# A change to a kernel

A Trainium2 kernel in raw Bass. Each change is traced through the code before it is run; then its result is given, and at the end why.

## The inputs

From the reference program:

~~~python
D_MODEL = 1024
BATCH = 1
SEQ = 2048
DEPTH = 1
POOL_WINDOWS = (2, 4, 8, 16)
POOL_GROUPS = 4
POOL_GROUP_DIM = D_MODEL // 8
POOL_WIDTH = POOL_GROUPS * POOL_GROUP_DIM
HEAD_DIM = 64
ATT_PATTERNS = ((128, 1), (512, 4), (2048, 16))
HEADS_PER_GROUP = 4
N_ATT_HEADS = HEADS_PER_GROUP * len(ATT_PATTERNS)
ATT_WIDTH = N_ATT_HEADS * HEAD_DIM
ATT_OUT_WIDTH = HEADS_PER_GROUP * HEAD_DIM
ALIBI_MAX_BIAS = 8.0
ATT_BLOCK = 128
IN_WIDTH = POOL_WIDTH + 3 * ATT_WIDTH + 2 * D_MODEL
N_EXPERT_GROUPS = 4
EXPERTS_PER_GROUP = 8
N_EXPERTS = N_EXPERT_GROUPS * EXPERTS_PER_GROUP
EXPERT_TOPK = 2
D_EXPERT = D_MODEL // 2
MOE_BLOCK = 128
RMS_EPS = 1e-6
kernel_name = 'hybrid_pool_dilated_attn_hmoe_block'
_drawn_inputs = setup_inputs
def setup_inputs(seed: int = 0) -> dict:
    key = jax.random.key(seed)
    ks = jax.random.split(key, 24)
    f32 = jnp.float32
    L, D = DEPTH, D_MODEL
    def nrm(k, shape, scale):
        return jax.random.normal(k, shape, f32) * scale
    return {
        'x': nrm(ks[0], (BATCH, SEQ, D), 1.0),
        'c': nrm(ks[1], (BATCH, D), 1.0),
        'w_ada': nrm(ks[2], (L, D, 6 * D), 0.5 * D ** -0.5),
        'b_ada': nrm(ks[3], (L, 6 * D), 0.02),
        'g_pre_mix': 1.0 + nrm(ks[4], (L, D), 0.02),
        'g_post_mix': 1.0 + nrm(ks[5], (L, D), 0.02),
        'g_pre_ffn': 1.0 + nrm(ks[6], (L, D), 0.02),
        'g_post_ffn': 1.0 + nrm(ks[7], (L, D), 0.02),
        'w_in': nrm(ks[8], (L, D, IN_WIDTH), D ** -0.5),
        'w_pool_group': nrm(ks[9], (L, POOL_GROUPS, POOL_GROUP_DIM, POOL_GROUP_DIM), POOL_GROUP_DIM ** -0.5),
        'pool_scale': 1.0 + nrm(ks[10], (L, POOL_WIDTH), 0.02),
        'w_branch_pool': nrm(ks[11], (L, POOL_WIDTH, D), POOL_WIDTH ** -0.5),
        'w_branch_att': nrm(ks[12], (L, ATT_OUT_WIDTH, D), ATT_OUT_WIDTH ** -0.5),
        'w_out': nrm(ks[13], (L, D, D), D ** -0.5),
        'w_group_router': nrm(ks[14], (L, D, N_EXPERT_GROUPS), D ** -0.5),
        'b_group_router': nrm(ks[15], (L, N_EXPERT_GROUPS), 0.01),
        'w_expert_router': nrm(ks[16], (L, D, N_EXPERTS), D ** -0.5),
        'b_expert_router': nrm(ks[17], (L, N_EXPERTS), 0.01),
        'w_exp_gate': nrm(ks[18], (L, N_EXPERTS, D, D_EXPERT), D ** -0.5),
        'w_exp_up': nrm(ks[19], (L, N_EXPERTS, D, D_EXPERT), D ** -0.5),
        'w_exp_down': nrm(ks[20], (L, N_EXPERTS, D_EXPERT, D), D_EXPERT ** -0.5),
    }
def setup_inputs(seed=0):
    import zlib
    import numpy as np
    out = dict(_drawn_inputs(seed))
    spreads = {}
    factors = {'g_post_ffn': 8.0, 'b_group_router': 4.119, 'b_expert_router': 3.374}
    for name, (base, spread) in spreads.items():
        noise = np.random.default_rng([zlib.crc32(name.encode()), seed]).standard_normal(out[name].shape)
        drawn = base * np.exp(spread * noise) if base else spread * noise
        out[name] = jnp.asarray(drawn.astype(out[name].dtype))
    for name, factor in factors.items():
        out[name] = (out[name] * factor).astype(out[name].dtype)
    return out
~~~

## The kernel

This version passes the check below. Parts that the changes do not touch are left out, as marked.

~~~python
from contextlib import ExitStack
import concourse.bass as bass
from concourse import mybir
P = 128
D = 1024
SEQ = 2048
KD = D // P
TILES = SEQ // P
TG = SEQ // 512
POOL_WINDOWS = (2, 4, 8, 16)
POOL_TILES = len(POOL_WINDOWS)
HEADS = 12
HPG = 4
DILATIONS = (1, 4, 16)
# ... lines 15 to 21 left out
NB = 64
SUM_TILES = 20
NR = EG + NE
# ... lines 25 to 35 left out
ds = bass.ds
class Chain:
    def __init__(self, eng, sem):
        self.eng, self.sem, self.at, self.n = eng, sem, 0, 0
    def link(self, ins):
        self.n += 1
        ins.then_inc(self.sem, 1)
        self.eng.wait_ge(self.sem, self.at + self.n)
    def turn(self, at):
        self.at, self.n = at, 0
# ... lines 46 to 55 left out
        return self.sems[-1]
    def clear(self):
        self.nc.clear_and_free_semaphores(self.sems)
        self.nc.all_engine_barrier()
def project(nc, x, c, g_pre_mix, ident, w_in, w_ada, h_hi, h_lo, proj, b_ada, gains, mod_dram, y_sum, w_branch_pool, w_branch_att, w_out,
            branch_cut, out_cut, first_qk):
# ... lines 62 to 67 stand in the diff
        w_rest = s.sb("w_rest", [P, 4 * D])
        cut = s.sb("cut", [P, 2, CUT])
        cut_loaded = [s.sem(f"cut_loaded{i}") for i in range(CUT_RAW)]
        cut_hi_ready, cut_lo_ready, cut_stored = (s.sem(n) for n in ("cut_hi_ready", "cut_lo_ready", "cut_stored"))
        ones = s.sb("ones", [P, 1])
        rest_loaded, rest_used, ones_ready, bias_loaded, row_summed, row_added, gain_loaded, mod_ready, mod_stored, zeroed, sum_zeroed = (
# ... lines 74 to 79 left out
        sums = first_qk
        inv = s.sb("inv", [P, 16])
        psum = s.ps("psum", [P, 2, TG, 512])
# ... lines 83 to 90 left out
        acc = sums[:, :, :].rearrange("p a t -> p (a t)")
        act_c, ccol, cexp = s.sb("act_c", [P, KD]), s.sb("ccol", [P, KD]), s.sb("cexp", [P, KD])
        ada_rows, ada_cols = s.sb("rows", [3 * KD, P]), s.sb("cols", [P, 3 * KD])
        shift, scale = s.sb("shift", [P, KD]), s.sb("scale", [P, KD])
# ... lines 95 to 97 left out
        chunk_loaded = [s.sem(f"chunk_loaded{r}") for r in range(RING)]
        x_loaded = [s.sem(f"x_loaded{i}") for i in range(XBUF)]
        (exp_ready, acc_zero, chunk_used, eps_ready, cols_turned, mod_summed, mod_taken, squared, rooted, recips,
         even_scaled, odd_scaled, turned, h_ready, h_hi_ready, h_lo_ready) = (s.sem(n) for n in (
             "exp_ready", "acc_zero", "chunk_used", "eps_ready", "cols_turned", "mod_summed", "mod_taken", "squared",
             "rooted", "recips", "even_scaled", "odd_scaled", "turned", "h_ready", "h_hi_ready", "h_lo_ready"))
        PAIRS = IN_TILES // 2
        LATER = (KP_MIX + KD) * D // CUT
        assert LATER <= 4 * (PAIRS - CUT_PAIR) and SUM_TILES == 4 * (PAIRS - ZERO_PAIR) and ADA_PAIR + KD < ROW_PAIR
        mod_row = w_rest[0:1, :]
# ... lines 108 to 120 stand in the diff
        def x_landed(eng, t):
            eng.wait_ge(x_loaded[t % XBUF], 16 * (t // XBUF + 1))
        def h_of(g):
            return sums[:, g % 2, :].rearrange("p (k c) -> p k c", c=WIDE)
        def group(t, g):
            return t[:, :, ds(g * WIDE, WIDE)]
        def turn_bank(step):
            return psum[:, 1, 2 + step % 2, :].rearrange("p (k c) -> p k c", c=WIDE)
# ... lines 129 to 133 left out
        def later_cut(n, part):
            t, cols = n * CUT // D, ds(n * CUT % D, CUT)
            return branch_cut[part, ds(t * P, P), cols] if t < KP_MIX else out_cut[part, ds((t - KP_MIX) * P, P), cols]
        def later_of(j):
            return [n for n in range(4 * (j - CUT_PAIR), 4 * (j - CUT_PAIR) + 4) if 0 <= n < LATER]
        def later_raw(n):
            return w_rest[:, ds((n % CUT_RAW) * CUT, CUT)]
        with nc.Block() as block:
            @block.sync
            def _(sp):
# ... lines 144 to 153 left out
                def load_x(t):
                    sp.dma_start(x_tile(t), x[0, ds(t * P, P), :]).then_inc(x_loaded[t % XBUF], 16)
                ada = w_ada[0].rearrange("(p k) n -> p k n", k=KD)
                sp.dma_start(ccol[:, :], c.rearrange("b (p k) -> (b p) k", k=KD)).then_inc(c_loaded, 16)
                for k in range(KD):
# ... lines 159 to 172 stand in the diff
                    if t >= XBUF:
                        sp.wait_ge(turned, QUARTERS * ((t - XBUF) // G + 1))
                    load_x(t)
                def pair_of_tiles(j):
                    for u in range(2):
# ... lines 178 to 181 left out
                for j in range(1, PAIRS):
                    pair_of_tiles(j)
                    if 0 <= j - ADA_PAIR < KD:
                        sp.wait_ge(rest_used, j - ADA_PAIR + 1)
                        sp.dma_start(w_rest[:, :], ada[:, j - ADA_PAIR, 2 * D:6 * D]).then_inc(rest_loaded, 16)
# ... lines 187 to 216 left out
            def _(act):
# ... lines 218 to 221 left out
                def mean_square(t):
                    x_landed(act, t)
                    if t:
                        act.wait_ge(squared, t)
                    nc.scalar.activation(sq, x_tile(t), ACT.Square, accum_out=ms[:, t:t + 1]).then_inc(squared, 1)
                    act.wait_ge(squared, t + 1)
                    nc.scalar.activation(root[:, t:t + 1], ms[:, t:t + 1], ACT.Sqrt, scale=1.0 / D,
                                         bias=eps[:, 0:1]).then_inc(rooted, 1)
# ... lines 230 to 238 stand in the diff
                        for t in range(2 * g + 4, 2 * g + 6):
                            mean_square(t)
                    act.wait_ge(h_ready, QUARTERS * (g + 1))
                    nc.scalar.activation(group(h_hi, g), h_of(g), ACT.Copy).then_inc(h_hi_ready, 1)
                    if g + 2 < GROUPS:
                        t = 2 * g + 5
                        act.wait_ge(recips, t + 1)
                        nc.scalar.activation(x_tile(t), x_tile(t), ACT.Copy, scale=rstd[:, t:t + 1]).then_inc(odd_scaled, 1)
                for j in range(1, PAIRS):
                    for u in range(2):
                        weight_high(j, u)
                    for n in later_of(j):
# ... lines 251 to 255 left out
                        for part in range(2):
                            act.dma_start(later_cut(n, part), cut[:, part, :]).then_inc(cut_stored, 16)
# ... lines 258 to 269 left out
            def _(pe):
                for u in range(2):
                    pe.sem_inc(summed[u], TG)
                def three(u, tg, k):
                    tok = ds(tg * 512, 512)
                    bank = psum[:, u, tg, :]
# ... lines 276 to 278 left out
                def pair_of_tiles(j):
                    for u in range(2):
                        pe.wait_ge(lo_ready[u], j + 1)
                        for tg in range(TG):
                            pe.wait_ge(taken[u], TG * j + tg + 1)
                            for k in range(KD):
                                mm = three(u, tg, k)
                            mm.then_inc(summed[u], 1)
                def turn(step):
                    g, q = divmod(step, QUARTERS)
                    if q == 0:
                        pe.wait_ge(even_scaled, 4 if g < 2 else g + 3)
                        if g >= 2:
                            pe.wait_ge(odd_scaled, g - 1)
                    if step >= 2:
                        pe.wait_ge(h_ready, step - 1)
                    for k in range(2):
                        for m in range(G):
                            tr = pe.transpose(turn_bank(step)[:, k, ds(m * P, P)], x_tile(G * g + m)[:, ds((2 * q + k) * P, P)],
                                              ident[:, :])
                    tr.then_inc(turned, 1)
                def first_pair(u, tg, first, last):
                    pe.wait_ge(lo_ready[u], 1)
                    pe.wait_ge(h_lo_ready, 2 * tg + 2)
                    for k in range(KD):
                        mm = three(u, tg, k)
                        for step in range(first + (last - first) * k // KD, first + (last - first) * (k + 1) // KD):
                            turn(step)
# ... lines 307 to 318 stand in the diff
                first_pair(0, 1, 18, 22)
                first_pair(1, 1, 22, 26)
                first_pair(0, 2, 26, 32)
                first_pair(0, 3, 32, 32)
                pe.wait_ge(h_ready, QUARTERS * GROUPS)
                first_pair(1, 2, 32, 32)
# ... lines 325 to 329 left out
                for n in range(8):
# ... lines 331 to 334 left out
                    pe.matmul(psum[0:1, 0, n % TG, :], ones[:, :], acc[:, ds(n * 512, 512)], start=True, stop=True).then_inc(row_summed, 1)
# ... lines 336 to 339 left out
            def _(dve):
                chain = Chain(dve, steps)
                dve.memset(ones[:, :], 1.0).then_inc(ones_ready, 1)
                for u in range(2):
                    dve.sem_inc(taken[u], TG)
                for t in range(15):
                    last = dve.memset(inv[:, t:t + 1], 1.0 / (t + 1))
                chain.link(last)
                dve.memset(mod_acc, 0.0).then_inc(acc_zero, 1)
                dve.wait_ge(exp_ready, 1)
                chain.link(dve.tensor_scalar(cexp[:, :], cexp[:, :], 1.0, None, ALU.add))
# ... lines 351 to 362 stand in the diff
                def scale_x(t):
                    dve.wait_ge(recips, t + 1)
                    x_landed(dve, t)
                    dve.tensor_scalar(x_tile(t), x_tile(t), rstd[:, t:t + 1], None, ALU.mult).then_inc(even_scaled, 1)
# ... lines 367 to 384 stand in the diff
                    for q in range(QUARTERS):
# ... lines 386 to 391 stand in the diff
                            ins = dve.tensor_scalar(h_of(g)[:, k, :], turn_bank(step)[:, n, :], scale[:, k:k + 1], shift[:, k:k + 1],
                                                    ALU.mult, ALU.add)
                        ins.then_inc(h_ready, 1)
                    if g + 2 < GROUPS:
                        reciprocal(2 * g + 4)
# ... lines 397 to 399 left out
                def take(j, u, dilation):
                    view = out[:, u, :].rearrange("p (r m) -> p m r", r=dilation)
                    per = 512 // dilation
                    for tg in range(TG):
                        dve.wait_ge(summed[u], TG * j + TG + tg + 1)
                        ins = dve.tensor_copy(view[:, ds(tg * per, per), :],
                                              psum[:, u, tg, :].rearrange("p (m r) -> p m r", r=dilation))
                        ins.then_inc(taken[u], 1)
                for j in range(POOL_TILES // 2):
                    for u in range(2):
# ... lines 410 to 416 left out
                        while reach < window:
                            new = sums[:, reach.bit_length() % 2, :]
# ... lines 419 to 422 left out
                        chain.link(dve.tensor_tensor(now[:, :head], now[:, :head], inv[:, :head], ALU.mult))
                        chain.link(dve.tensor_tensor(chan[:, :head], now[:, :head], chan[:, :head], ALU.subtract))
                        chain.link(dve.scalar_tensor_tensor(out=chan[:, head:], in0=now[:, head:], scalar=1.0 / window,
                                                            in1=chan[:, head:], op0=ALU.mult, op1=ALU.subtract))
                        dve.sem_inc(tile_done[u], 1)
                first = POOL_TILES // 2
                dve.memset(acc, 0.0).then_inc(rest_used, 1)
                for j in range(first, PAIRS):
# ... lines 431 to 433 left out
                    for u in range(2):
                        dve.wait_ge(stored[u], 16 * j)
                        take(j, u, DILATIONS[(j - first) % len(DILATIONS)] if j < FIRST_GATE else 1)
# ... lines 437 to 439 left out
                        if u == 0 and 0 <= k < KD:
                            dve.wait_ge(rest_loaded, 16 * k + 16)
                            dve.wait_ge(rest_used, k + 1)
                            dve.scalar_tensor_tensor(out=acc, in0=w_rest[:, :], scalar=act_c[:, k:k + 1], in1=acc,
                                                     op0=ALU.mult, op1=ALU.add).then_inc(rest_used, 1)
                        if u == 0 and j == ROW_PAIR:
                            dve.wait_ge(gain_loaded, 16 * len(gains))
                            dve.scalar_tensor_tensor(out=mod_of(2), in0=mod_of(2), scalar=1.0, in1=gain_of(1),
                                                     op0=ALU.add, op1=ALU.mult).then_inc(mod_ready, 1)
                            dve.tensor_tensor(mod_of(0), mod_of(0), gain_of(0), ALU.mult).then_inc(mod_ready, 1)
                            dve.tensor_tensor(mod_of(3), mod_of(3), gain_of(2), ALU.mult).then_inc(mod_ready, 1)
                    if j == ROW_PAIR - 1:
                        dve.wait_ge(bias_loaded, 16)
                        for n in range(8):
                            cols = ds(n * 512, 512)
                            dve.wait_ge(row_summed, n + 1)
                            dve.tensor_tensor(mod_row[:, cols], psum[0:1, 0, n % TG, :], mod_row[:, cols], ALU.add).then_inc(row_added, 1)
# ... lines 457 to 471 left out
def attend(nc, proj, ident, att, branch_cut, w_pool_group, pool_scale, wb_hi, wb_lo, wg, scale, pooled,
           w_group_router, w_expert_router, b_group_router, b_expert_router, wr, rbias, first_qk):
    units = []
    for g, dilation in enumerate(DILATIONS):
        blocks_of_residue = TILES // dilation
        width = P if blocks_of_residue == 1 else 2 * P
        step = 512 // width
        for pair in range(PAIRS_OF_GROUP):
            for b in range(0, TILES, step):
                units.append((g, pair, b, step, width))
# ... lines 482 to 488 left out
    with ExitStack() as ctx:
# ... lines 490 to 516 left out
        def copy_turn(eng, copy, turn, a, dst):
            eng.wait_ge(turned[a], turn + 1)
# ... lines 519 to 531 left out
        with nc.Block() as block:
            @block.sync
            def _(sp):
# ... lines 535 to 545 left out
                sp.dma_start(scale[:, :], pool_scale[0].rearrange("(g p) -> p g", p=P),
# ... lines 547 to 552 left out
                for n, (g, pair, b, step, width) in enumerate(units):
# ... lines 554 to 559 left out
                    if width == P:
                        dst = rows[b:b + step, 0, :, ds(2 * pair * ROW, 2 * ROW)].rearrange("r i f -> i r f")
                    else:
                        dst = rows[b // per, b % per:b % per + step, :, ds(2 * pair * ROW, 2 * ROW)].rearrange("n i f -> i n f")
                    sp.wait_ge(res_ready, n + 1)
                    sp.dma_start(dst, res[:, n % RES, 0:step, :, :].rearrange("p b a f -> p b (a f)")).then_inc(stored[n % RES], 16)
# ... lines 566 to 570 left out
            def _(pool):
# ... lines 572 to 585 left out
                for q in range(6):
# ... lines 587 to 589 left out
                    for a in range(2):
# ... lines 591 to 594 left out
                        pool.tensor_scalar(bias[:, q % 2, a, 0:w], src[:, :], -slope, None, ALU.mult).then_inc(bias_ready, 1)
                    if 1 <= q <= 3:
                        for k in range(2 * q - 2, 2 * q):
                            for part, w in enumerate((wb_hi, wb_lo)):
                                pool.dma_start(w[:, k, :], branch_cut[part, ds(k * P, P), :]).then_inc(branch_loaded, 16)
            @block.tensor
            def _(pe):
                def scores(n):
                    g, pair, b, step, width = units[n]
# ... lines 604 to 608 left out
                    for m in range(step):
                        blk = b + m
                        before = max(blk - 1, 0) if width == 2 * P else blk
                        for a in range(2):
                            part = ds(64 * a, 64)
                            if width == 2 * P and blk == 0:
                                for half in range(2):
                                    mm = pe.matmul(p_score[:, n % 2, a, ds(half * P, P)], qk(q, 0)[part, 0:P],
                                                   qk(q, 1)[part, 0:P], start=True, stop=True)
                                continue
                            mm = pe.matmul(p_score[:, n % 2, a, ds(m * width, width)],
                                           qk(q, 0)[part, ds(blk * P, P)],
                                           qk(q, 1)[part, ds(before * P, width)], start=True, stop=True)
                    mm.then_inc(scored, 1)
                def turn(index, tile):
                    for a in range(2):
                        if index:
                            pe.wait_ge(copied[a], index)
                        for m in range(4):
                            tr = pe.transpose(p_turn[:, a, ds(m * P, P)], tile(a, m), ident[:, :])
                        tr.then_inc(turned[a], 1)
                def turn_v(n):
                    q = pair_of[n]
                    if n in v_half_at:
                        pe.wait_ge(v_loaded[q % 2], 16 * (q // 2 + 1))
                        turn(turn_of[n] - 1, lambda a, m: v_raw[:, q % 2, ds((8 * v_half_at[n] + 4 * a + m) * P, P)])
                def turn_probs(n):
                    pe.wait_ge(exped, n + 1)
                    turn(turn_of[n], lambda a, m: prob[:, n % 2, a, ds(m * P, P)])
                def weigh(n):
                    g, pair, b, step, width = units[n]
# ... lines 640 to 645 left out
                    for a in range(2):
                        for m in range(step):
                            for half in range(halves):
                                blk = max(b + m + half + 1 - halves, 0)
                                mm = pe.matmul(p_out[:, n % 2, ds((m * 2 + a) * 64, 64)],
                                               probT[:, n % 2, a, ds((m * halves + half) * P, P)],
                                               v[:, q % 2, blk, ds(64 * a, 64)], start=(half == 0), stop=(half == halves - 1))
                    mm.then_inc(weighed, 1)
# ... lines 654 to 664 left out
            def _(act):
                def exps(n):
                    step, width = units[n][3:]
# ... lines 668 to 670 left out
                    for a in range(2):
                        for m in range(step):
# ... lines 673 to 688 left out
            def _(dve):
                def soft(n):
                    g, pair, b, step, width = units[n]
# ... lines 692 to 698 left out
                    first = width == P or b % (TILES // DILATIONS[g]) == 0
                    for a in range(2):
                        dve.scalar_tensor_tensor(out=score[:, n % 2, a, :], in0=p_score[:, n % 2, a, :], scalar=64 ** -0.5,
                                                 in1=bias[:, q % 2, a, ds(0 if first else 256, 512)],
                                                 op0=ALU.mult, op1=ALU.add).then_inc(biased, 1)
                    dve.wait_ge(biased, 2 * n + 2)
                    top = res[:, n % RES, 0:step, :, 64].rearrange("p b a -> p a b")
# ... lines 706 to 708 left out
                    dve.tensor_scalar(neg[:, n % 2, :, 0:step], top, -1.0, None, ALU.mult).then_inc(negated, 1)
                def take(n):
                    step = units[n][3]
                    dve.wait_ge(weighed, n + 1)
                    dve.tensor_copy(res[:, n % RES, 0:step, :, 0:64],
                                    p_out[:, n % 2, 0:step * P].rearrange("p (b a f) -> p b a f", a=2, f=64)
# ... lines 715 to 734 left out
    pe.matmul(bank, m_hi, w_hi, start=(k == 0), stop=False)
    pe.matmul(bank, m_hi, w_lo, start=False, stop=False)
    return pe.matmul(bank, m_lo, w_hi, start=False, stop=(k == KD - 1))
def merge(nc, proj, att, ident, w_hi, w_lo, wg, scale, pooled, z_hi, z_lo, out_cut, wo_hi, wo_lo, merged, y):
# ... lines 739 to 745 left out
    with ExitStack() as ctx:
# ... lines 747 to 751 left out
        part = s.sb("part", [P, 2, 3, HPG])
# ... lines 753 to 756 left out
        psum = s.ps("psum", [P, 4, 512])
# ... lines 758 to 770 left out
        y_bank = lambda turn: psum[:, turn % BANKS, :]
# ... lines 772 to 783 left out
        with nc.Block() as block:
# ... lines 785 to 854 left out
            def _(pe):
# ... lines 856 to 863 left out
                def turn(p):
                    pe.wait_ge(o_ready, p + 1)
                    if p >= 2:
                        pe.wait_ge(o_lo_ready, p - 1)
                    for k in range(KA):
                        for i in range(2):
                            tr = pe.transpose(y[:, 1, ds((p % 2) * 512 + (2 * k + i) * P, P)], o[:, p % 2, i, ds(k * P, P)], ident[:, :])
                    tr.then_inc(o_turned, 1)
                def branch(n, index, k0, k1, in_hi, in_lo):
# ... lines 873 to 876 left out
                    for k in range(k0, k1):
# ... lines 878 to 880 left out
                        mm = pe.matmul(bank, w_lo[:, k, cols], x_hi, start=False, stop=(k == k1 - 1))
                    mm.then_inc(y_summed, 1)
                mix_pooled(0, range(KP))
                for n, phase, d in steps_of_stage():
# ... lines 885 to 888 left out
                    if phase < CHUNKS:
# ... lines 890 to 892 left out
                        if d == 2:
                            turn(2 * phase)
                        if d == 4:
                            turn(2 * phase + 1)
# ... lines 897 to 909 left out
            def _(act):
# ... lines 911 to 916 left out
                def pooled_high(c, groups):
                    for g in groups:
                        n = KP * c + g
                        act.wait_ge(z_summed, n + 1)
                        nc.scalar.activation(z_hi[:, c % 2, g, :], z_bank(n), ACT.Copy, scale=scale[:, g:g + 1]).then_inc(z_hi_ready, 1)
# ... lines 922 to 950 left out
            def _(dve):
# ... lines 952 to 955 left out
                def pooled_low(c, groups):
                    for g in groups:
                        n = KP * c + g
                        dve.wait_ge(z_hi_ready, n + 1)
                        dve.scalar_tensor_tensor(out=z_lo[:, c % 2, g, :], in0=z_bank(n), scalar=scale[:, g:g + 1],
                                                 in1=z_hi[:, c % 2, g, :], op0=ALU.mult, op1=ALU.subtract).then_inc(z_lo_ready, 1)
# ... lines 962 to 964 left out
                def add_up(p):
# ... lines 966 to 973 left out
                    chain.link(dve.tensor_tensor(part[:, :, :, :], coef[:, :, :, :], hd[:, :, :, :, 65], ALU.mult))
                    chain.link(dve.tensor_reduce(total[:, :, :], part[:, :, :, :].rearrange("p i g h -> p i h g"), AX.X, ALU.add))
                    chain.link(dve.reciprocal(total[:, :, :], total[:, :, :]))
                    chain.link(dve.tensor_tensor(coef[:, :, :, :], coef[:, :, :, :], over_groups(total), ALU.mult))
                    term = hd.rearrange(all_heads)[:, :, 0:64]
                    chain.link(dve.tensor_tensor(term, term,
                                                 coef[:, :, :, :].rearrange("p i g h -> p (i g h)").unsqueeze(2)
                                                 .to_broadcast([P, 2 * 3 * HPG, 64]), ALU.mult))
# ... lines 982 to 986 left out
                def apply_p(n):
# ... lines 988 to 990 left out
                    dve.tensor_tensor(gate, y_bank(p_turn(n)), gate, ALU.mult).then_inc(y_taken, 1)
                def apply_a(n):
# ... lines 993 to 995 left out
                    dve.tensor_tensor(gate, y_bank(a_turn(n)), gate, ALU.mult).then_inc(y_taken, 1)
# ... lines 997 to 1018 left out
def choose(dve, chain, logits, c, first, end):
    n_tiles = end - first
    tiles = ds(first, n_tiles)
# ... lines 1022 to 1025 left out
    def first_highest(out, one_hot, tmp, values, highest, n):
        iota = c["iota_e"][:, 0:n]
        chain.link(dve.tensor_tensor(tmp, values, over_experts(highest, n), ALU.is_equal))
        chain.link(dve.scalar_tensor_tensor(out=tmp, in0=tmp, scalar=-float(NE), in1=over_tiles(iota, n), op0=ALU.mult, op1=ALU.add))
# ... lines 1030 to 1036 left out
    chain.link(dve.tensor_scalar(gtmp, gtmp, MASKED, -MASKED, ALU.mult, ALU.add))
# ... lines 1038 to 1042 left out
    chain.link(dve.scalar_tensor_tensor(out=el, in0=pick[:, 0, tiles, :], scalar=-3.0 * MASKED, in1=el, op0=ALU.mult, op1=ALU.add))
    chain.link(dve.tensor_reduce(top[:, 1, tiles], el, AX.X, ALU.max))
    first_highest(sel, pick[:, 1, tiles, :], etmp, el, top[:, 1, tiles], NE)
    chain.link(dve.tensor_tensor(c["both"][:, tiles, :], pick[:, 0, tiles, :], pick[:, 1, tiles, :], ALU.add))
    for t in range(first, end):
        chain.link(dve.tensor_tensor(c["prefix"][:, t + 1, :], c["prefix"][:, t, :], c["both"][:, t, :], ALU.add))
def mix_out(nc, x, merged, pooled, z_hi, z_lo, wo_hi, wo_lo, late_hi, late_lo, y, mod_dram, ident, wr, rbias, x1_dram, h_dram, logits,
            choice):
    with ExitStack() as ctx:
# ... lines 1052 to 1073 left out
        with nc.Block() as block:
            @block.sync
            def _(sp):
# ... lines 1077 to 1081 left out
                def load_x(t):
                    if t >= 2:
                        sp.wait_ge(x1_ready, t - 1)
                    sp.dma_start(xt[:, t % 2, :], x[0, ds(t * P, P), :]).then_inc(x_loaded[t % 2], 16)
                load_x(0)
# ... lines 1087 to 1089 left out
                load_x(1)
                for t in range(2, TILES):
                    if t + 2 < TILES:
                        load_merged(t + 2)
                    load_x(t)
            @block.scalar
            def _(act):
# ... lines 1097 to 1102 left out
                def squares(src, wait, col, squared, rooted, count):
# ... lines 1104 to 1108 left out
                    nc.scalar.activation(root[:, col:col + 1], ms[:, col:col + 1], ACT.Sqrt, scale=1.0 / D,
# ... lines 1110 to 1154 left out
            def _(pe):
                def product(t, half):
# ... lines 1157 to 1161 left out
                    for k in range(KD):
                        mm = out_tile(pe, bank, z_hi, z_lo, t, wo_hi, wo_lo, late_hi, late_lo, k, cols)
                    mm.then_inc(y_half, 1)
                def turn(t):
                    pe.wait_ge(h_ready, t + 1)
                    if t >= 1:
                        pe.wait_ge(hT_ready, t)
                    for k in range(KD):
                        tr = pe.transpose(turned_h[:, ds(k * P, P)], h[:, t % 2, ds(k * P, P)], ident[:, :])
                    tr.then_inc(h_turned, 1)
                def route(t):
# ... lines 1173 to 1175 left out
                    for k in range(KD):
                        mm = pe.matmul(p_logit[:, t % 2, 0:NR], hT[:, k, :], wr[:, k, :], start=(k == 0), stop=(k == KD - 1))
                    mm.then_inc(logit_summed, 1)
                pe.sem_inc(y_half, 4)
                for t in range(1, TILES + 1):
                    if t < TILES - 1:
                        product(t + 1, 0)
                    turn(t - 1)
# ... lines 1184 to 1187 left out
            def _(dve):
                chain = Chain(dve, steps)
                def scale_y(t):
# ... lines 1191 to 1196 left out
                    dve.scalar_tensor_tensor(out=x1[:, t % 3, :], in0=y[:, t % 2, :], scalar=rstd[:, t % 2:t % 2 + 1],
                                             in1=mod[:, 0, :], op0=ALU.mult, op1=ALU.mult).then_inc(y_scaled, 1)
                def scale_h(u):
# ... lines 1200 to 1206 left out
                    dve.scalar_tensor_tensor(out=h[:, u % 2, :], in0=x1[:, u % 3, :], scalar=rstd[:, col:col + 1],
                                             in1=mod[:, 2, :], op0=ALU.mult, op1=ALU.mult).then_inc(h_scaled, 1)
# ... lines 1209 to 1240 left out
        half, kp = divmod(g, 4)
# ... lines 1242 to 1251 left out
def route(nc, logits, choice, ident, table, slot_rows, slot_place, slot_share, raw_gu, raw_d, w_gate, w_up, w_down):
    L, T2 = TILES, 2
    with ExitStack() as ctx:
# ... lines 1255 to 1257 left out
        upper, ones = s.sb("upper", [P, P]), s.sb("ones", [P, P])
# ... lines 1259 to 1264 left out
        gmax, top, pick, both, prefix = (choice[n] for n in ("gmax", "top", "pick", "both", "prefix"))
# ... lines 1266 to 1285 left out
        with nc.Block() as block:
            @block.gpsimd
            def _(pool):
# ... lines 1289 to 1295 left out
                chain.link(pool.memset(ones[:, :], 1.0))
                pool.affine_select(out=upper[:, :], in_=ones[:, :], compare_op=ALU.is_gt, fill=0.0, base=0,
# ... lines 1298 to 1300 left out
                for c in range(T2):
                    pool.wait_ge(matched, c + 1)
                    rows = is_high[:, ds(c * L, L), :]
                    pool.tensor_tensor(value[:, ds(c * L, L), 0:NB], rows, token[:, :].unsqueeze(2).to_broadcast([P, L, NB]), ALU.mult
# ... lines 1305 to 1307 left out
            def _(pe):
                pe.wait_ge(picked, 1)
                pe.wait_ge(consts, 1)
                pe.matmul(p_total[:, 0:NE], ones[:, :], prefix[:, L, :], start=True, stop=True).then_inc(ranked, 1)
                pe.matmul(p_rank[:, :], upper[:, :], both.rearrange("p t e -> p (t e)"), start=True, stop=False)
                pe.matmul(p_rank[:, :], ones[:, :], prefix[:, 0:L, :].rearrange("p t e -> p (t e)"), start=False, stop=True
                          ).then_inc(ranked, 1)
                for n in range(T2 * L):
# ... lines 1316 to 1319 left out
                    mm = pe.matmul(p_rows[:, 0:2 * NB], is_low[:, n, :], value[:, n, :], start=(n == 0), stop=(n == T2 * L - 1))
                mm.then_inc(rows_summed, 1)
                pe.wait_ge(entries_ready, 1)
                for r in range(3):
                    mm = pe.matmul(p_table[0:1, ds(r * (NB + 1), NB + 1)], entries[:, r:r + 1], ident[0:NB + 1, 0:NB + 1],
                                   start=True, stop=True)
                mm.then_inc(table_turned, 1)
# ... lines 1327 to 1332 left out
            def _(act):
# ... lines 1334 to 1337 left out
                for c in range(T2):
                    act.wait_ge(matched, c + 1)
                    for t in range(L):
                        ins = nc.scalar.activation(value[:, c * L + t, NB:2 * NB], is_high[:, c * L + t, :], ACT.Copy,
                                                   scale=share[:, c, t:t + 1])
                    ins.then_inc(shares_ready, 1)
            @block.vector
            def _(dve):
# ... lines 1346 to 1355 left out
                chain.link(tt(gsum[:, :], gsum[:, :], d[:, :], ALU.mult))
                chain.link(dve.reciprocal(share[:, 0, :], gsum[:, :]))
                chain.link(tt(share[:, 1, :], share[:, 0, :], ex[:, :], ALU.mult))
# ... lines 1359 to 1413 left out
def experts(nc, table, slot_rows, slot_place, slot_share, ident, h_dram, raw_gu, raw_d, w_gate, w_up, w_down, y_sum, x1_dram,
            gate_dram, out):
    RING = 8
    with ExitStack() as ctx:
# ... lines 1418 to 1446 left out
        y_loaded = [s.sem(f"y_loaded{i}") for i in range(RING)]
        y_stored = [s.sem(f"y_stored{i}") for i in range(RING)]
# ... lines 1449 to 1452 left out
        def y_landed(eng, t):
            eng.wait_ge(y_loaded[t % RING], 16 * (t // RING + 1))
# ... lines 1455 to 1478 left out
        with nc.Block() as block:
            @block.sync
            def _(sp):
# ... lines 1482 to 1496 left out
                def load_y(t):
                    sp.dma_start(y_tile(t), y_sum[ds(t * P, P), :]).then_inc(y_loaded[t % RING], 16)
# ... lines 1499 to 1501 left out
                for t in range(TILES):
                    sp.wait_ge(summed, t + 1)
                    sp.dma_start(out[0, ds(t * P, P), :], y_tile(t)).then_inc(y_stored[t % RING], 16)
                    if t < TILES - PARTS:
                        sp.dma_start(x1_part(t, raw_gu, raw_d), x1_dram[ds((PARTS + t) * P, P), :]).then_inc(late_loaded[t], 16)
                    if 1 <= t and t - 1 + RING < TILES:
                        sp.wait_ge(y_stored[(t - 1) % RING], 16 * ((t - 1) // RING + 1))
                        load_y(t - 1 + RING)
                for i in range(RING):
                    sp.wait_ge(y_stored[i], 16 * len(range(i, TILES, RING)))
# ... lines 1512 to 1543 left out
            def _(pe):
                pe.sem_inc(turned[1], 4)
                def turn(half, tiles, src, count):
                    pe.wait_ge(lo_taken[half], count)
                    for m in range(tiles):
                        tr = pe.transpose(p_turn[:, half, ds(m * P, P)], src(m), ident[:, :])
                    tr.then_inc(turned[half], 1)
# ... lines 1551 to 1557 left out
                def block_of(b):
                    n = entry(pe, 2, b, NE) + 1
                    def gate_up(half, kp):
                        g = 4 * half + kp
                        pe.wait_ge(lo_ready[g], n)
                        for k in range(2):
                            for m in range(2):
                                mm = three(p_gu[:, half, m, 0:H2], xT_hi[:, 2 * kp + k, :], xT_lo[:, 2 * kp + k, :],
                                           hi_gu[:, g, m, k, :], lo_gu[:, g, m, k, :], kp + k == 0, kp == 3 and k == 1)
                        mm.then_inc(used[g], 1)
                    def down(k):
                        pe.wait_ge(lo_ready[GU + k], n)
                        for half in range(2):
                            cols = ds(half * 512, 512)
                            mm = three(p_y[:, half, :], hT_hi[:, k, :], hT_lo[:, k, :], hi_d[:, k, cols], lo_d[:, k, cols],
                                       k == 0, k == KE - 1)
                        mm.then_inc(used[GU + k], 1)
# ... lines 1575 to 1603 left out
            def _(act):
# ... lines 1605 to 1610 left out
                def block_of(b):
# ... lines 1612 to 1634 left out
                    nc.scalar.activation(ys[:, :], p_y[:, :, :].rearrange("p a c -> p (a c)"), ACT.Copy,
                                         scale=slot_share[:, ds(b, 1)]).then_inc(y_ready, 1)
# ... lines 1637 to 1655 left out
            def _(dve):
# ... lines 1657 to 1704 left out
                for t in range(TILES):
# ... lines 1706 to 1708 left out
                    dve.scalar_tensor_tensor(out=y_tile(t), in0=y_tile(t), scalar=rstd[:, t:t + 1],
                                             in1=mod[:, :], op0=ALU.mult, op1=ALU.mult).then_inc(scaled, 1)
                    add(t)
def build(nc, x, c, w_ada, b_ada, g_pre_mix, g_post_mix, g_pre_ffn, g_post_ffn, w_in, w_pool_group, pool_scale,
# ... lines 1713 to 1725 left out
    with ExitStack() as ctx:
# ... lines 1727 to 1731 left out
        first_qk = ahead.enter_context(nc.sbuf_tensor("first_qk", [P, 2, SEQ], F32, side="right"))
# ... lines 1733 to 1740 left out
        with ExitStack() as mixed:
# ... lines 1742 to 1744 left out
            wg, scale = mid("wg", [P, POOL_TILES, P]), mid("pool_scale", [P, POOL_TILES])
# ... lines 1746 to 1784 left out
~~~

## The check

Each version is built for the chip and then run in the instruction-level simulator with its race detector on. The run must end, and the outputs must be finite and agree with the reference within bounds. A version can fail by a data race, a semaphore race, a deadlock, NaN or inf, wrong values, a read of memory that it has not written, or a refusal by the build. The simulator fills memory that was never written with NaN and refuses most reads of bytes that still belong to an earlier tile.

## Change 1, to the kernel above

~~~diff
--- before.py
+++ after.py
@@ -62,6 +62,7 @@
     COLS, RING, XBUF, G = 2 * D, 3, 8, 2
     GROUPS, QUARTERS, WIDE = TILES // G, 4, G * P
     FIRST_GATE = GATE_TILE // 2
+    X_FIRST, HALF = 3, KD // 2
     assert IN_TILES // 2 - FIRST_GATE == KD
     with ExitStack() as ctx:
         s = Scope(nc, ctx, "proj")
@@ -108,13 +109,13 @@
         zero = w_rest[:, ds(2 * D, D)]
         mod_of = lambda m: w_rest[0:1, ds(m * D, D)]
         gain_of = lambda m: acc[0:1, ds(m * D, D)]
-        mod_acc = sums[:, 0, :]
-        mod_cols = psum[:, 0, 2, 0:2 * KD]
+        mod_acc = sums[:, 1, :]
+        mod_cols = lambda half, m: psum[:, 0, 1 + half, ds(m * HALF, HALF)]
         bias_cols = psum[:, 0, 3, 0:3 * KD]
         sq = cut[:, :, :].rearrange("p a f -> p (a f)")
         def chunk(k):
             r = k % RING
-            return w_rest[:, ds(r * COLS, COLS)] if r < 2 else sums[:, 1, :]
+            return w_rest[:, ds(r * COLS, COLS)] if r < 2 else sums[:, 0, :]
         def x_tile(t):
             i = t % XBUF
             return out[:, i // 2, ds(i % 2 * D, D)] if i < 4 else w_rest[:, ds((i - 4) * D, D)]
@@ -159,14 +160,13 @@
                     if k >= RING:
                         sp.wait_ge(chunk_used, k - RING + 1)
                     sp.dma_start(chunk(k), ada[:, k, 0:COLS]).then_inc(chunk_loaded[k % RING], 16)
+                    if k == X_FIRST:
+                        for t in range(2 * G):
+                            load_x(t)
                     if k == 0:
                         sp.dma_start(ada_rows[0:2 * KD, :], b_ada[0, 0:COLS].rearrange("(k p) -> k p", p=P)).then_inc(rows_loaded, 16)
                         sp.dma_start(ada_rows[2 * KD:3 * KD, :], g_pre_mix[0].rearrange("(k p) -> k p", p=P)).then_inc(rows_loaded, 16)
-                load_x(0)
-                load_x(1)
                 load(0, 0)
-                load_x(2)
-                load_x(3)
                 load(0, 1)
                 sp.wait_ge(chunk_used, KD)
                 for t in range(4, TILES):
@@ -230,9 +230,9 @@
                 act.wait_ge(c_loaded, 16)
                 nc.scalar.activation(cexp[:, :], ccol[:, :], ACT.Exp, scale=-1.0).then_inc(exp_ready, 1)
                 act.wait_ge(eps_ready, 1)
+                for t in range(2 * G):
+                    mean_square(t)
                 for u in range(2):
-                    mean_square(2 * u)
-                    mean_square(2 * u + 1)
                     weight_high(0, u)
                 for g in range(GROUPS):
                     if g + 2 < GROUPS:
@@ -307,12 +307,17 @@
                     mm.then_inc(summed[u], 1)
                 pe.wait_ge(rows_loaded, 32)
                 pe.transpose(bias_cols, ada_rows[:, :], ident[0:3 * KD, 0:3 * KD]).then_inc(cols_turned, 1)
+                for step in range(2):
+                    turn(step)
                 pe.wait_ge(ones_ready, 1)
                 pe.wait_ge(chunk_used, KD)
-                for n in range(2 * KD):
-                    mm = pe.matmul(mod_cols[:, n:n + 1], mod_acc[:, ds(n * P, P)], ones[:, :], start=True, stop=True)
-                mm.then_inc(mod_summed, 1)
-                for step in range(10):
+                for half in range(2):
+                    for m in range(2):
+                        for i in range(HALF):
+                            mm = pe.matmul(mod_cols(half, m)[:, i:i + 1], mod_acc[:, ds((KD * m + HALF * half + i) * P, P)], ones[:, :],
+                                           start=True, stop=True)
+                    mm.then_inc(mod_summed, 1)
+                for step in range(2, 10):
                     turn(step)
                 first_pair(0, 0, 10, 14)
                 first_pair(1, 0, 14, 18)
@@ -351,12 +356,6 @@
                 chain.link(dve.reciprocal(cexp[:, :], cexp[:, :]))
                 chain.link(dve.tensor_tensor(act_c[:, :], cexp[:, :], ccol[:, :], ALU.mult))
                 dve.wait_ge(acc_zero, 1)
-                for k in range(KD):
-                    dve.wait_ge(chunk_loaded[k % RING], 16 * (k // RING + 1))
-                    if k:
-                        dve.wait_ge(chunk_used, k)
-                    dve.scalar_tensor_tensor(out=mod_acc, in0=chunk(k), scalar=act_c[:, k:k + 1], in1=mod_acc,
-                                             op0=ALU.mult, op1=ALU.add).then_inc(chunk_used, 1)
                 def reciprocal(t):
                     dve.wait_ge(rooted, t + 1)
                     dve.reciprocal(rstd[:, t:t + 1], root[:, t:t + 1]).then_inc(recips, 1)
@@ -367,18 +366,33 @@
                 def h_low(g):
                     dve.wait_ge(h_hi_ready, g + 1)
                     dve.tensor_tensor(group(h_lo, g), h_of(g), group(h_hi, g), ALU.subtract).then_inc(h_lo_ready, 1)
+                def add_chunk(k):
+                    dve.wait_ge(chunk_loaded[k % RING], 16 * (k // RING + 1))
+                    if k:
+                        dve.wait_ge(chunk_used, k)
+                    dve.scalar_tensor_tensor(out=mod_acc, in0=chunk(k), scalar=act_c[:, k:k + 1], in1=mod_acc,
+                                             op0=ALU.mult, op1=ALU.add).then_inc(chunk_used, 1)
+                def modulation(half):
+                    first = HALF * half
+                    part = ds(first, HALF)
+                    dve.wait_ge(mod_summed, half + 1)
+                    dve.tensor_tensor(shift[:, part], mod_cols(half, 0), ada_cols[:, part], ALU.add).then_inc(mod_taken, 1)
+                    dve.tensor_tensor(scale[:, part], mod_cols(half, 1), ada_cols[:, ds(KD + first, HALF)], ALU.add
+                                      ).then_inc(mod_taken, 1)
+                    dve.wait_ge(mod_taken, 2 * half + 3)
+                    chain.link(dve.scalar_tensor_tensor(out=scale[:, part], in0=scale[:, part], scalar=1.0,
+                                                        in1=ada_cols[:, ds(2 * KD + first, HALF)], op0=ALU.add, op1=ALU.mult))
+                for k in range(KD - 2):
+                    add_chunk(k)
                 dve.wait_ge(cols_turned, 1)
                 dve.tensor_copy(ada_cols[:, :], bias_cols).then_inc(mod_taken, 1)
-                for t in range(4):
+                for t in range(2 * G):
                     reciprocal(t)
                     scale_x(t)
-                dve.wait_ge(mod_summed, 1)
+                for k in range(KD - 2, KD):
+                    add_chunk(k)
                 dve.wait_ge(mod_taken, 1)
-                dve.tensor_tensor(shift[:, :], mod_cols[:, 0:KD], ada_cols[:, 0:KD], ALU.add).then_inc(mod_taken, 1)
-                dve.tensor_tensor(scale[:, :], mod_cols[:, KD:2 * KD], ada_cols[:, KD:2 * KD], ALU.add).then_inc(mod_taken, 1)
-                dve.wait_ge(mod_taken, 3)
-                chain.link(dve.scalar_tensor_tensor(out=scale[:, :], in0=scale[:, :], scalar=1.0, in1=ada_cols[:, 2 * KD:3 * KD],
-                                                    op0=ALU.add, op1=ALU.mult))
+                modulation(0)
                 for g in range(GROUPS):
                     if g >= 2:
                         dve.wait_ge(h_lo_ready, g - 1)
@@ -386,6 +400,8 @@
                         step = QUARTERS * g + q
                         if g and q == 2:
                             h_low(g - 1)
+                        if g == 0 and q == 2:
+                            modulation(1)
                         dve.wait_ge(turned, step + 1)
                         for n in range(2):
                             k = 2 * q + n
~~~

### Trace

1. Hunks in order.
   - Constants: `X_FIRST, HALF = 3, KD // 2`, that is 3 and 4.
   - `mod_acc` moves from `sums[:, 0, :]` to `sums[:, 1, :]`. `chunk` with r = 2 moves the other way. `mod_cols` becomes a lambda onto `psum[:, 0, 1 + half, ...]`, in slots (0,1) and (0,2).
   - SP: x tiles 0 to 3 load right after chunk 3 instead of around `load(0, u)`.
   - ACT: four `mean_square` calls come before both `weight_high(0, u)`.
   - PE: `turn(0)` and `turn(1)` come before the modulation matmuls. Those matmuls split into two halves, each incrementing `mod_summed`.
   - DVE: `add_chunk` and `modulation` become functions. Chunks 0 to 5 come first, then the bias copy, scaling of x 0 to 3, chunks 6 and 7, and `modulation(0)`. `modulation(1)` runs at g = 0, q = 2.

2. Names and shapes. `mod_cols(half, m)` is a [128, 4] view, and `[:, i:i+1]` slices it again, as `x_tile(...)[:, ds(...)]` slices a view. KD = 8, so columns m*4..m*4+3 hold the shift (m = 0) and the scale (m = 1). The source block is `KD * m + HALF * half + i`: half 0 gives 0-3 and 8-11, half 1 gives 4-7 and 12-15. These are the 16 blocks of 2048 columns, each once. `modulation(half)` writes `shift[:, part]` with part = 0-3 or 4-7. It reads `ada_cols` at part, 8+first and 16+first, the old operands cut in two. Each tensor_tensor has one PSUM input, as the Trainium skill's PSUM page demands.

3. SP loop. For k = 0, 1, 2 there is no wait; k = 3 waits `chunk_used` 1, k = 5 waits 3, k = 7 waits 5. Tiles 0 to 3 go to `out[:, 0..1, ...]`, since i < 4, not to `w_rest`, where chunks r = 0 and 1 live. Could the earlier issue overwrite chunk data? No: `x_tile` touches `w_rest` only for i >= 4, and those loads still follow `sp.wait_ge(chunk_used, KD)`. `x_loaded[0..3]` each get one 16 here; their second DMA waits on `turned`.

4. Swap of the sums halves. Chunks 2 and 5 go to `sums[:, 0, :]`. The memset of `mod_acc` covers `sums[:, 1, :]` and is waited through `acc_zero`. Chunk 5 is issued after `chunk_used` 3, so chunk 2 has been read. `h_of(0)` is `sums[:, 0, :]`, first written at step 0; `add_chunk(7)` waits `chunk_used` 7, which covers chunk 5's read. Chunk 5's DMA was waited by `chunk_loaded[2]` >= 32. That half closes.

5. `h_of(1)` is `sums[:, 1, :]`, the accumulator. Could DVE overwrite it while PE still reads it for half 1? The first write is at g = 1, q = 0. Before it, at g = 0, q = 2, `modulation(1)` waits `mod_summed` >= 2, attached to the last matmul of half 1. The Trainium skill's TensorE page says matmuls complete in program order, so all 16 reads are done. Without the swap, `h_of(0)` would have overlapped half 1's operand; with it, step 0 leaves the accumulator alone.

6. `mod_summed` increments. `mm.then_inc(mod_summed, 1)` is aligned with `for m`, inside `for half`, so there are two increments. `modulation(0)` waits 1 and `modulation(1)` waits 2. Only PE increments it.

7. `mod_taken`. The bias copy gives 1, and `dve.wait_ge(mod_taken, 1)` precedes `modulation(0)`. That gives 2 and 3 and waits 3; `modulation(1)` gives 4 and 5 and waits 5. All increments are from DVE in its own order, and each wait equals the total issued so far. The in-place scale update follows the wait and is then waited by `chain.link`. One more link merely advances `self.n`; no printed line waits on an absolute value of `steps`.

8. First use of the second half. At q = 0 and 1, k = 2q + n is 0 to 3, covered by half 0. At q = 2, k = 4 and 5; `modulation(1)` runs before that step's `turned` wait and arithmetic. `scale[:, 4:8]` is disjoint from columns still read by steps 0 and 1. At g >= 1 all columns are ready.

9. Deadlock question: DVE now scales x before finishing chunks, and PE turns before waiting for chunks. DVE adds chunks 0 to 5, which need DMA and, through `act_c`, ACT's first Exp. It waits `cols_turned`, which PE gives after `rows_loaded` 32, loaded at k = 0. It then waits `rooted` 1 to 4 from ACT. ACT's mean squares need x 0 to 3, issued after `chunk_used` 1, and `eps_ready`. Who raises `eps_ready` is in left-out lines; the printed DVE prologue and the moved lines do not raise it, so likely no moved line delays it.
   DVE reaches `even_scaled` 4, then adds chunks 6 and 7; chunk 7 needed `chunk_used` 5, long met. PE's turns 0 and 1 need `even_scaled` 4 and no `h_ready`, as step < 2. PE then waits `chunk_used` 8, which DVE reaches without PE. PE writes both halves, and turn 2 waits `h_ready` 1, which needs `modulation(0)` and `turned` 1. At q = 2 DVE needs `mod_summed` 2, raised before turn 2. No cycle.

10. ACT order. `mean_square` still runs t = 0, 1, 2, 3, with `squared` waits t and t+1. `weight_high(0, u)` waits on loads that SP issues without waiting for x 4. Tile 4's mean square waits x 4, issued after `chunk_used` 8, which step 9 shows depends only on the first four mean squares. `sq` on `cut` keeps its order.

11. Scaling x in place. `scale_x(t)` waits `recips` t+1, hence `rooted` t+1. ACT issued that Sqrt only after `squared` t+1, so its read of x is over. PE reads only after `even_scaled` 4.

12. PSUM. `turn_bank` uses slots (1,2) and (1,3), the bias slot (0,3), modulation (0,1) and (0,2). Each slot is 512 fp32, one 2 KiB bank. While DVE reads half 0 in (0,1), PE writes half 1 in (0,2); during `modulation(1)` PE may run turn 2 in (1,2), which DVE has released by `h_ready` 1. Different banks throughout.
   Each modulation matmul has start and stop on its own column. The Trainium skill's PSUM page says first_mm clears bits, not data, so earlier columns survive and nothing accumulates onto them.

13. Reuse of slot (0,1) is new: `first_pair(0, 1, 18, 22)` writes it. Is DVE's read over? That call waits `h_lo_ready` 4, raised by `h_low(3)` on DVE, long after the `mod_taken` waits of 3 and 5. `first_pair(0, 2, ...)` on (0,2) waits 6. `first_pair(0, 0, ...)` uses (0,0), free of modulation. Closed.

14. Weighing. The riskiest new access is the write of `h_of(1)` over the accumulator, closed by `dve.wait_ge(mod_summed, half + 1)` with half = 1 before q = 2 of group 0. Bank (0,1) reuse is closed by `h_lo_ready`. Counts, column maps and wait chains agree; the rest is reordering with unchanged arithmetic. The forecast is a pass, with small doubt from left-out lines.

Verdict before the run: it passes the check (chance of passing: 94 in 100).

### Result

The version passed the check. It also gave the right result on a Trainium2 chip.

## Why change 1 passed

A near version failed with a data race:

~~~text
PsumBankConflict: PSUM bank conflict (core 0): DVE READ(proj_psum) and the earlier PE WRITE(proj_psum) both use PSUM bank 2, partitions 0-31, and nothing orders them: the earlier instruction is PE instruction #25 and engine DVE is only synchronized with PE instructions through #17.
Prior Instruction I-943 :  PE Matmult out=[dt.float32@proj_psum_set+1039:[[4096, 128], [1, 1]]] in=[dt.float32@proj_ones_set:[[1, 128], [1, 1]], dt.float32@first_qk_set+1920:[[4096, 128], [1, 128]]] start_tensor_calc=True stop_tensor_calc=True tile_size=(128, 128) tile_position=(0, 0)  update:S[proj_mod_summed]++1
[cut]
~~~

From that version to this one:

~~~diff
--- before.py
+++ after.py
@@ -110,11 +110,11 @@
         mod_of = lambda m: w_rest[0:1, ds(m * D, D)]
         gain_of = lambda m: acc[0:1, ds(m * D, D)]
-        mod_acc = sums[:, 0, :]
-        mod_cols = psum[:, 0, 2, 0:2 * KD]
+        mod_acc = sums[:, 1, :]
+        mod_cols = lambda half, m: psum[:, 0, 1 + half, ds(m * HALF, HALF)]
         bias_cols = psum[:, 0, 3, 0:3 * KD]
         sq = cut[:, :, :].rearrange("p a f -> p (a f)")
         def chunk(k):
             r = k % RING
-            return w_rest[:, ds(r * COLS, COLS)] if r < 2 else sums[:, 1, :]
+            return w_rest[:, ds(r * COLS, COLS)] if r < 2 else sums[:, 0, :]
         def x_tile(t):
             i = t % XBUF
@@ -313,6 +313,8 @@
                 pe.wait_ge(chunk_used, KD)
                 for half in range(2):
-                    for n in [KD * m + HALF * half + i for m in range(2) for i in range(HALF)]:
-                        mm = pe.matmul(mod_cols[:, n:n + 1], mod_acc[:, ds(n * P, P)], ones[:, :], start=True, stop=True)
+                    for m in range(2):
+                        for i in range(HALF):
+                            mm = pe.matmul(mod_cols(half, m)[:, i:i + 1], mod_acc[:, ds((KD * m + HALF * half + i) * P, P)], ones[:, :],
+                                           start=True, stop=True)
                     mm.then_inc(mod_summed, 1)
                 for step in range(2, 10):
@@ -375,6 +377,6 @@
                     part = ds(first, HALF)
                     dve.wait_ge(mod_summed, half + 1)
-                    dve.tensor_tensor(shift[:, part], mod_cols[:, part], ada_cols[:, part], ALU.add).then_inc(mod_taken, 1)
-                    dve.tensor_tensor(scale[:, part], mod_cols[:, ds(KD + first, HALF)], ada_cols[:, ds(KD + first, HALF)], ALU.add
+                    dve.tensor_tensor(shift[:, part], mod_cols(half, 0), ada_cols[:, part], ALU.add).then_inc(mod_taken, 1)
+                    dve.tensor_tensor(scale[:, part], mod_cols(half, 1), ada_cols[:, ds(KD + first, HALF)], ALU.add
                                       ).then_inc(mod_taken, 1)
                     dve.wait_ge(mod_taken, 2 * half + 3)
~~~

The easiest place to break is the split of the modulation into halves. After the first `mod_summed` increment, `modulation(0)` on DVE reads half 0's columns while PE may still be writing half 1.

In the near version both halves lay in `psum[:, 0, 2, 0:2 * KD]`. The message names an unordered DVE read and PE write in bank 2. The write is at offset 1039, column 15, the last matmul of half 1. By the printed PE order there is 1 bias transpose, 8 transposes in two turns and 8 matmuls in half 0, which makes 17, and half 1 ends at 25. These match the message's #17 and #25, so the DVE read is likely one of `modulation(0)`; the message does not name its line. Disjoint columns do not help: the Trainium skill's PSUM page says two engines collide on the same bank and quadrant.

This version's `psum[:, 0, 1 + half, ...]` puts half 0 in bank 1 and half 1 in bank 2. `dve.wait_ge(mod_summed, half + 1)` then orders each read after its own half.

The sums swap closes a second overlap, not run alone: with `mod_acc` in `sums[:, 0, :]`, step 1 writes columns 512 to 1023 of `h_of(0)`, which are half 1's blocks 4 to 7.

The trace in hindsight. The forecast was right. Step 12 decided it, by setting the read in (0,1) against the write in (0,2); step 5 closed the accumulator's overlap. Step 14 ranked the accumulator first, though the near version's run met the bank conflict.

Step 10 is false in "depends only on the first four mean squares": `chunk_used` 8 also needs the chunk loads and, as step 9 itself lists, `cols_turned`. The conclusion stands, since none of these waits for x 4. Step 9 is false in the same way in "which DVE reaches without PE": DVE adds chunks 6 and 7 only after its wait on `cols_turned`, which PE raises. No cycle follows, since PE raises it before its own wait on `chunk_used` 8.

Step 9 on `eps_ready` and step 10 on the loads behind `weight_high(0, u)` rested partly on left-out lines. The completed run settles that no deadlock arose there. The separate chip run gave the right result.

To carry over. When a PE result is split so that DVE starts on the first part while PE writes the second, check that the parts lie in different PSUM banks, and that DVE does not overwrite the operand of the matmuls still to come.
